# A change to a kernel

A Trainium2 kernel in raw Bass for eight cores. Each change is traced through the code before it is run; then its result is given, and at the end why.

## The inputs

From the reference program:

~~~python
D_MODEL = 1024
BATCH = 8
SEQ = 2048
DEPTH = 4
DEC_BATCH = 128
DEC_SEQ = 4
PAST_LEN = 16384
PAGE_SIZE = 128
N_MIXERS = 2
N_CONV = (DEPTH + 1) // 2
N_POOL = DEPTH // 2
CONV_W = 3
POOL_WINDOWS = (2, 4, 8, 16)
N_POOL_GROUPS = len(POOL_WINDOWS)
POOL_GROUP = D_MODEL // N_POOL_GROUPS
POOL_HIST = max(POOL_WINDOWS) - 1
D_FF = 2816
N_NORMS = 6
EPS = 1e-6
kernel_name = "macaron_conv_pool_hybrid_step"
def setup_inputs(seed: int = 0) -> dict:
    key = jax.random.key(seed)
    ks = jax.random.split(key, 14)
    f32 = jnp.float32
    nrm = lambda k, shape, sc: jax.random.normal(k, shape, f32) * sc
    return {
        "x_prompt": nrm(ks[0], (BATCH, SEQ, D_MODEL), 1.0),
        "x_sample": nrm(ks[1], (DEC_BATCH, DEC_SEQ, D_MODEL), 1.0),
        "state_conv": nrm(ks[2], (N_CONV, DEC_BATCH, CONV_W - 1, D_MODEL), 1.0),
        "state_pool": nrm(ks[3], (N_POOL, DEC_BATCH, POOL_HIST, D_MODEL), 1.0),
        "norm_gains": 1.0 + nrm(ks[4], (DEPTH, N_NORMS, D_MODEL), 0.1),
        "ffn_w_gate": nrm(ks[5], (DEPTH, 2, D_MODEL, D_FF), D_MODEL ** -0.5),
        "ffn_w_up": nrm(ks[6], (DEPTH, 2, D_MODEL, D_FF), D_MODEL ** -0.5),
        "ffn_w_down": nrm(ks[7], (DEPTH, 2, D_FF, D_MODEL), D_FF ** -0.5),
        "conv_w_in": nrm(ks[8], (N_CONV, D_MODEL, 3 * D_MODEL), D_MODEL ** -0.5),
        "conv_kernel": nrm(ks[9], (N_CONV, CONV_W, D_MODEL), CONV_W ** -0.5),
        "conv_w_out": nrm(ks[10], (N_CONV, D_MODEL, D_MODEL), D_MODEL ** -0.5),
        "pool_w_group": nrm(ks[11], (N_POOL, N_POOL_GROUPS, POOL_GROUP, POOL_GROUP), POOL_GROUP ** -0.5),
        "pool_scale": 1.0 + nrm(ks[12], (N_POOL, D_MODEL), 0.1),
    }
~~~

## The kernel

This version passes the check below. Parts that the changes do not touch are left out, as marked.

~~~python
import heapq
import numpy as np
import concourse.bass as bass
import concourse.mybir as mybir
from concourse.bass_utils import run_bass_kernel_spmd
F32 = mybir.dt.float32
BF16 = mybir.dt.bfloat16
AF = mybir.ActivationFunctionType
ALU = mybir.AluOpType
AX = mybir.AxisListType
D = 1024
NCH = 8
NFC = 22
G0 = 16
NPR = 1024
NSS = 8
NTOK = 1056
TS = 352
NTILE = 3
NPASS = 2
PAD = 16
ACW = PAD + TS
EPS = 1e-6
# ... lines 24 to 32 stand in the diff
def c_act(n, sb=False):
    return 0.172 + 0.000833 * n + (0.022 if sb else 0.0)
# ... lines 35 to 41 stand in the diff
class Sched:
    def __init__(self, nc):
        self.nc = nc
        self.ops = []
        self.lastw = {}
        self.readers = {}
        self.sem = {n: nc.alloc_semaphore("s_" + n) for n in ("pe", "act", "dve", "pool")}
# ... lines 49 to 62 left out
    def op(self, eng, fns, cost, reads=(), writes=(), vts=(), prio=0, margin=0.0, dma=None, nbytes=0,
           tbl=None, final=False, wvt=False):
        o = Op()
        o.idx = len(self.ops)
        o.eng = eng
        o.fns = fns if isinstance(fns, list) else [fns]
        o.cost = cost
        o.prio = (prio, o.idx)
        o.margin = margin
        o.tbl = tbl
        o.final = final
        o.dma = (self.dma_sem(dma), nbytes) if dma else None
        deps = {}
        def dep(d, kind):
            if d is not None and d is not o:
                if deps.get(d.idx, "war") == "war":
                    deps[d.idx] = kind
        for r in reads:
            dep(self.lastw.get(r), "raw")
        for w in writes:
            dep(self.lastw.get(w), "waw")
            for q in self.readers.get(w, ()):
                dep(q, "war")
        for r in reads:
            self.readers.setdefault(r, []).append(o)
        for w in writes:
            self.lastw[w] = o
            self.readers[w] = []
        o.valloc = []
        o.vuse = list(vts)
        for v in vts:
            if not self.vt_ops[v]:
# ... lines 95 to 101 stand in the diff
        o.ndep = len(deps)
        for d in deps:
            self.ops[d].succ.append(o)
        o.ready = 0.0
        o.end = None
        o.bank = None
        self.ops.append(o)
# ... lines 109 to 121 left out
    def deadlines(self):
# ... lines 123 to 128 left out
        for o in reversed(self.glob):
            d = due.get(o.idx, t + 50.0)
            end = d + o.cost
            for q in o.succ:
                end = min(end, late[q.idx] - (0.0 if q.eng == o.eng else LAT[o.eng]) - q.margin)
            for i in self.after.get(o.idx, ()):
                end = min(end, late[i] - LAT[o.eng])
# ... lines 136 to 151 left out
    def run(self):
# ... lines 153 to 157 left out
        self.after = {}
# ... lines 159 to 182 left out
        while done < n:
            best = None
            for e in engs:
# ... lines 186 to 191 left out
                while a:
                    pr, i = a[0]
                    o = ops[i]
                    if o.valloc:
# ... lines 196 to 199 left out
                        st = max(free[e], max(banks[b]["t"] for b in bk))
                    else:
                        st = free[e]
# ... lines 203 to 235 left out
            st, e, i, ina = best
# ... lines 237 to 351 left out
    def emit(self, streams, finals):
# ... lines 353 to 355 left out
        class FirstWait:
# ... lines 357 to 359 left out
            def __getattr__(self, name):
# ... lines 361 to 363 left out
                def g(*a, **k):
                    ins = attr(*a, **k)
                    if self._pend is not None and hasattr(ins, "_wait_ge"):
                        s_, v_ = self._pend
                        self._pend = None
                        ins._wait_ge(s_, v_)
# ... lines 370 to 380 left out
        with nc.Block() as block:
# ... lines 382 to 394 left out
            def _(h):
                replay("sp", h)
                for s, v in finals.items():
                    h.wait_ge(sem(s), v)
def build_program():
    nc = bass.Bass("TRN2", target_bir_lowering=False)
    S = Sched(nc)
    TW = NCH * TS
    x_in = nc.dram_tensor("x_in", [NPASS, NTILE, 128, TW], F32, kind="ExternalInput").ap()
    sconv = nc.dram_tensor("sconv", [2, NPASS, 128, NCH * 16], F32, kind="ExternalInput").ap()
    spool = nc.dram_tensor("spool", [2, NPASS, 128, NCH * NSS * 19], F32, kind="ExternalInput").ap()
# ... lines 406 to 410 left out
    params_d = nc.dram_tensor("params", [128, 256], F32, kind="ExternalInput").ap()
    y_o = nc.dram_tensor("y_o", [NPASS, NTILE, 128, TW], F32, kind="ExternalOutput").ap()
    cs_p = nc.dram_tensor("cs_p", [2, 128, NCH * 2], F32, kind="ExternalOutput").ap()
    cs_s = nc.dram_tensor("cs_s", [2, NPASS, 128, NCH * 16], F32, kind="ExternalOutput").ap()
    ps_p = nc.dram_tensor("ps_p", [2, 128, NCH * PAD], F32, kind="ExternalOutput").ap()
    ps_s = nc.dram_tensor("ps_s", [2, NPASS, 128, NCH * NSS * 19], F32, kind="ExternalOutput").ap()
    sb = nc.alloc_sbuf_tensor
    x = [sb(f"x{t}", [128, NCH, TS], F32) for t in range(NTILE)]
    h = [sb(f"h{t}", [128, NCH, TS], BF16) for t in range(NTILE)]
    accb = [sb(f"acc{t}", [128, NCH, ACW], F32) for t in range(NTILE + 1)]
# ... lines 421 to 427 stand in the diff
        return f, w, [("h", t, c) if own else ("sqp", c) for c in range(NCH)]
# ... lines 429 to 435 stand in the diff
    tiny = sb("tiny", [128, 1], F32)
    invc = sb("invc", [128, 4, PAD], F32)
    chist = sb("chist", [128, NCH, 16], F32)
    csamp = sb("csamp", [128, NCH, 16], F32)
    convh = sb("convh", [128, 2, NCH, 2], F32)
    poolh = sb("poolh", [128, 2, NCH, PAD], F32)
    pinit = sb("pinit", [128, 4], F32)
    tmpf = sb("tmpf", [128, 2, PAD], F32)
    wins = sb("wins", [128, 2, 64], F32)
    SCR = 2368
    scr = sb("scr", [128, SCR], F32)
# ... lines 447 to 449 left out
    SPW = NCH * NSS * 19
    winb = [scr[:, SPW + i * 368:SPW + (i + 1) * 368] for i in range(3)]
    CONV_KEYS = [("z", i, k) for i in range(3) for k in ("h", "m", "s", "sh")] + [("tb", i) for i in range(3)]
    POOL_KEYS = ["S0", "S1"] + [("win", i) for i in range(3)]
    banks = [nc.alloc_psum_tensor(f"ps{i}", [128, 512], F32) for i in range(NBANK)]
    def B(v):
        return banks[S.vbank[v]]
# ... lines 457 to 463 stand in the diff
             writes=[("x", 0, c) for c in (2 * i, 2 * i + 1)], dma=f"xs{i}", nbytes=2 * TS * 512, prio=-3)
    S.op("dve", lambda v: v.memset(ones_bf[:], 1.0), 0.2, writes=["ones"])
    S.op("dve", lambda v: v.memset(epst[:], EPS), 0.1, writes=["eps"])
    S.op("dve", lambda v: v.memset(convh[:], 0.0), 0.1, writes=[("convh", 0), ("convh", 1)])
    S.op("dve", lambda v: v.memset(poolh[:], 0.0), 0.3, writes=[("poolh", 0), ("poolh", 1)])
    for g in range(4):
        w = 2 << g
        S.op("pool", lambda v, g=g, w=w: v.memset(invc[:, g, :], 1.0 / w), 0.1, writes=[("invc", g)], prio=-3)
        for i in range(min(w - 1, 15)):
            S.op("pool", lambda v, g=g, i=i: v.memset(invc[:, g, i:i + 1], 1.0 / (i + 1)), 0.1, writes=[("invc", g)], prio=-3)
    gv = params[:, 0:192].rearrange("p (l n c) -> p l n c", l=NLAYER, n=6)
    for n in (1, 5):
# ... lines 476 to 484 stand in the diff
        st["ru"] = (u0 + n) % RG
        k = min(n, RG - u0)
        for i, u, k in ((0, u0, k), (k, 0, n - k)):
            if k:
                S.op("pool", lambda g_, i=i, u=u, k=k: g_.dma_start(out=ring[:, u:u + k, :].rearrange("p a b -> p (a b)"),
                                                                    in_=src[:, i * 256:(i + k) * 256]),
                     0.55, reads=st["behind"], writes=[("ru", u + a) for a in range(k)], dma=f"ring{st['ld'] % 28}", nbytes=k * 65536, prio=-1)
                st["ld"] += 1
# ... lines 493 to 496 left out
    def rk(units, b0, b1):
        return [("ru", u) for u in units[b0 // 2:(b1 + 1) // 2]]
    def role(a, new):
        ks = {"acc": [("acc", a, c) for c in range(NCH)] + [("ah", a)], "g0": [("g0", a, jj) for jj in range(G0)],
              "gc": [("gc", a, u, c) for u in range(2) for c in range(NCH)]}
        S.claim(ks[new], [k for r in ks if r != new for k in ks[r]])
    def piece(n, f, reads, v, vts):
        for b0 in range(0, n, PIECE):
            b1 = min(n, b0 + PIECE)
            def fo(pe, b0=b0, b1=b1):
                for b in range(b0, b1):
                    mm = f(pe, b, b == 0, b == n - 1)
# ... lines 509 to 520 stand in the diff
        def ones_mm(src, lo, hi, first, last, ks):
            def f(pe):
                for c in range(lo, hi):
                    mm = pe.matmul(B(v)[:, 0:TS], lhsT=ones_bf[:], rhs=src[:, c, :], start=(first and c == lo), stop=(last and c == hi - 1))
                return mm
            S.op("pe", f, (hi - lo) * MM, reads=["ones"] + ks, vts=[v], prio=P_STAT, margin=0.6)
        def add(dst, i0, i1, n, reads, writes):
            S.op("dve", lambda v_: v_.tensor_tensor(out=dst, in0=room[:, i0:i0 + n, :], in1=room[:, i1:i1 + n, :], op=ALU.add),
                 c_dve(n * TS), reads=reads, writes=writes, prio=P_CH, margin=0.1)
        if m == 8:
            for c0 in range(0, NCH, step):
                cs = list(range(c0, c0 + step))
# ... lines 533 to 539 stand in the diff
            add(room[:, 0:2, :], 0, 2, 2, fk(0, 4), fk(0, 2))
            srcs(range(4, 6), room[:, 2:4, :], [fk(2, 3), fk(3, 4)])
            add(room[:, 0:2, :], 0, 2, 2, fk(0, 4), fk(0, 2))
            srcs(range(6, 8), room[:, 2:4, :], [fk(2, 3), fk(3, 4)])
            if m == 2:
                add(sqs[q][:], 0, 2, 2, fk(0, 4), qk)
            else:
                add(room[:, 0:2, :], 0, 2, 2, fk(0, 4), fk(0, 2))
                add(sqs[q][:, 0:1, :], 0, 1, 1, fk(0, 2), qk)
            ones_mm(sqs[q], 0, m, True, True, qk)
        stat_finish(t, v)
    def sq_wide(t, src, key, off):
        def s(cs, out, oks):
            c0, n = cs[0], len(cs)
            S.op("act", lambda a: a.activation(out=out[:, 0:n, :], in_=src[:, c0:c0 + n, off:off + TS], func=AF.Square),
                 c_act(n * TS, True), reads=[(key, t, c) for c in cs], writes=sum(oks[0:n], []), prio=P_CH, margin=0.1)
        return s
    def bank_out(t, dc, v, gain, out, oks, sqscale=None, fin=False):
# ... lines 558 to 564 stand in the diff
        S.op("act", lambda a: a.activation(out=accb[a_][:, dc, PAD:ACW], in_=B(v)[:, 0:TS], func=AF.Copy, scale=params[:, gain:gain + 1]),
# ... lines 566 to 584 stand in the diff
        for hf in range(2):
            o = 4 * hf
            ak = [("acc", a_, o + i) for i in range(4)]
            xk = [("x", t, o + i) for i in range(4)]
            S.op("dve", lambda v, o=o: v.tensor_tensor(out=A[:, o:o + 4, PAD:ACW], in0=A[:, o:o + 4, PAD:ACW], in1=r4, op=ALU.mult),
                 c_dve(4 * TS), reads=ak + [("rr", b)], writes=ak, prio=P_CH, margin=0.1)
            S.op("dve", lambda v, o=o: v.tensor_tensor(out=x[t][:, o:o + 4, :], in0=x[t][:, o:o + 4, :],
# ... lines 592 to 598 stand in the diff
        for o, n in ((0, 3), (3, 3), (6, 2)):
            rn = bass.AP(rr[b][:].tensor, rr[b][:].offset, [list(rr[b][:].ap[0]), [0, n], [1, TS]])
            ak = [("acc", a_, o + i) for i in range(n)]
            xk = [("x", t, o + i) for i in range(n)]
            S.op("dve", lambda v, o=o, n=n, rn=rn: v.tensor_tensor(out=A[:, o:o + n, PAD:ACW], in0=A[:, o:o + n, PAD:ACW], in1=rn, op=ALU.mult),
                 c_dve(n * TS), reads=ak + [("rr", b)] + order, writes=ak, prio=P_CH)
            S.op("dve", lambda v, o=o, n=n: v.tensor_tensor(out=x[t][:, o:o + n, :], in0=x[t][:, o:o + n, :], in1=A[:, o:o + n, PAD:ACW], op=ALU.add),
                 c_dve(n * TS), reads=ak + xk, writes=xk, prio=P_CH)
            order = xk
            S.op("sp", lambda e, o=o, n=n: e.dma_start(out=y_o[p, t][:, o * TS:(o + n) * TS],
                                                       in_=x[t][:, o:o + n, :].rearrange("p a b -> p (a b)")), 0.06,
                 reads=xk, dma=f"yl{o}", nbytes=n * TS * 512, final=True)
    later = []
    def gview(t, u, jj):
        a_ = cur[t]
        if jj < G0:
            return accw[a_][:, jj * TS:(jj + 1) * TS], ("g0", a_, jj)
        return gt[u][:, jj - G0, :], ("g", u, jj - G0)
    def ffn_ab(t, u, jj, slot, k1=False):
        q = st["q"] % 3
        st["q"] += 1
        va, vb = S.vt(), S.vt()
        for v, o in ((va, 0), (vb, 8)):
            def fa(pe, v=v, o=o):
                for k in range(NCH):
                    mm = pe.matmul(B(v)[:, 0:TS], lhsT=blk(slot, o + k), rhs=h[t][:, k, :],
                                   start=(k == 0), stop=(k == NCH - 1))
                return mm
            if k1:
# ... lines 628 to 634 stand in the diff
             c_act(TS), writes=[("sa", q)], vts=[va], prio=P_EV, tbl="silu")
        gv_, gk = gview(t, u, jj)
        S.op("dve", lambda v_: v_.tensor_tensor(out=gv_, in0=B(vb)[:, 0:TS], in1=sa[q][:], op=ALU.mult),
             c_dve(TS), reads=[("sa", q)], writes=[gk], vts=[vb], prio=P_EV)
    def ffn_down(t, u, gains, wds, m, fin):
        gs = [gview(t, u, jj) for jj in range(NFC)]
        cur[t], cur[NTILE] = cur[NTILE], cur[t]
        role(cur[t], "acc")
        def half(cs, out, oks):
            for i, dc in enumerate(cs):
                v = S.vt()
                def f1(pe, b, s_, e_, v=v, dc=dc):
                    return pe.matmul(B(v)[:, 0:TS], lhsT=blk(wds[dc], b), rhs=gs[b][0], start=s_, stop=e_)
                piece(NFC, f1, lambda b0, b1, dc=dc: [g[1] for g in gs[b0:b1]] + rk(wds[dc], b0, b1), v, [v])
                bank_out(t, dc, v, gains + dc, out[:, i, :], oks[i], fin=fin)
        norm_stats(t, half, m, step=1 if fin else 4)
# ... lines 651 to 653 left out
    NWARM = 34
    def first_half():
        S.op("act", lambda a: a.activation(out=tiny[:], in_=epst[:], func=AF.Ln), 0.2, reads=["eps"], writes=["tiny"], prio=-3, tbl="lnexp")
        wv = S.vt()
        for i in range(NWARM):
            def wf(pe):
                for _ in range(4):
# ... lines 661 to 671 stand in the diff
                ffn_ab(0, 0, k, slots[k], k == 0)
            if k >= LEAD:
                ffn_ab(1, 0, k - LEAD, slots[k - LEAD], k == LEAD)
        for jj in range(G0):
            ffn_ab(2, 0, jj, slots[jj])
    def ffn(f, finish, m, first=False, extra=None):
        l, n = f // 2, 1 + 4 * (f % 2)
        if first:
            first_half()
            st["ord"] = 1
        else:
            slots = [load_ab(f, jj) for jj in range(G0)]
# ... lines 684 to 690 stand in the diff
        wds = [load_w(wd[f, dc], NFC // 2) for dc in range(NCH)]
        if extra is not None:
            extra()
        for t in range(NTILE):
            u = st["u"] % 2
            st["u"] += 1
            for jj in range(G0, NFC):
                ffn_ab(t, u, jj, slots[jj - G0])
            fin = f == 2 * NLAYER - 1 and m(t) == 8
            if fin:
                S.op("act", lambda a: a.activation(out=tiny[:], in_=epst[:], func=AF.Ln), 0.2, reads=["eps", ("sa", (st["q"] - 1) % 3)],
                     writes=["tiny"], prio=P_EV, tbl="lnexp")
            ffn_down(t, u, gcol(l, n, 0), wds, m(t), fin)
            while later:
                later.pop(0)()
            finish(t)
    def s6(ap):
        return ap.rearrange("p (s k) -> p s k", k=6)
    def s4(ap):
        return ap.rearrange("p (s k) -> p s k", k=4)
    def conv_tile(j, p, t, slots, wos, finish):
        last = p == NPASS - 1
        kcol = lambda k, c: 192 + (j * 3 + k) * 8 + c
        u = st["u"] % 2
        st["u"] += 1
        smp = t == NTILE - 1
        npr = NPR - 2 * TS if smp else TS
        W = npr + (48 if smp else 0)
        sp_ = cur[NTILE]
        def gc(c):
            return accw[sp_][:, (u * NCH + c) * TS:(u * NCH + c + 1) * TS]
        for c in range(NCH):
            iz = st["z"] % 3
            st["z"] += 1
            q = st["q"] % 3
            st["q"] += 1
# ... lines 727 to 744 left out
            if smp:
# ... lines 746 to 748 left out
                S.op("pool", lambda g_, z=z, c=c, npr=npr: g_.tensor_copy(
                    out=s6(z[:, 2 + npr:2 + npr + 48])[:, :, 0:2], in_=chist[:, c, :].rearrange("p (s k) -> p s k", k=2)),
                    0.2, reads=["chist"], writes=[("z", iz, "sh")], prio=P_EV)
                S.op("pool", lambda g_, z=z, c=c, npr=npr: g_.tensor_copy(
                    out=csamp[:, c, :].rearrange("p (s k) -> p s k", k=2), in_=s6(z[:, 2 + npr:2 + npr + 48])[:, :, 4:6]),
                    0.2, reads=zk, writes=[("csamp", c)], prio=P_EV)
            S.op("pool", lambda g_, z=z, c=c, npr=npr: g_.tensor_copy(out=convh[:, j, c, :], in_=z[:, npr:npr + 2]), 0.2,
                 reads=zk, writes=[("convh", j, c)], prio=P_EV)
            k0, k1, k2 = kcol(0, c), kcol(1, c), kcol(2, c)
            S.op("act", lambda a, z=z, t_=t_, W=W, k0=k0: a.activation(out=t_[:, 0:W], in_=z[:, 0:W], func=AF.Copy,
                                                                    scale=params[:, k0:k0 + 1]), c_act(W, True) + 0.09,
                 reads=zk + ["params"], writes=[("tb", iz)], prio=P_EV)
            for kk, off in ((k1, 1), (k2, 2)):
                S.op("dve", lambda v_, z=z, t_=t_, W=W, kk=kk, off=off: v_.scalar_tensor_tensor(
                    out=t_[:, 0:W], in0=z[:, off:off + W], scalar=params[:, kk:kk + 1], in1=t_[:, 0:W],
                    op0=ALU.mult, op1=ALU.add), c_dve(W), reads=zk + [("tb", iz)], writes=[("tb", iz)], prio=P_EV)
            S.op("dve", lambda v_, t_=t_, vb=vb, npr=npr, u=u, c=c: v_.tensor_tensor(
                out=gc(c)[:, 0:npr], in0=B(vb)[:, 0:npr], in1=t_[:, 0:npr], op=ALU.mult), c_dve(npr),
                reads=[("tb", iz)], writes=[("gc", sp_, u, c)], vts=[vb], prio=P_EV)
            if smp:
                S.op("dve", lambda v_, t_=t_, vb=vb, npr=npr, u=u, c=c: v_.tensor_tensor(
                    out=s4(gc(c)[:, npr:TS]), in0=s4(B(vb)[:, npr:TS]), in1=s6(t_[:, npr + 2:npr + 50])[:, :, 0:4], op=ALU.mult),
                    0.2, reads=[("tb", iz)], writes=[("gc", sp_, u, c)], vts=[vb], prio=P_EV)
        if smp:
            S.op("sp", lambda e: e.dma_start(out=cs_s[j, p], in_=csamp[:].rearrange("p a b -> p (a b)")), 0.06,
                 reads=[("csamp", c) for c in range(NCH)], dma="cs_s", nbytes=65536, final=True)
            if last:
                S.op("sp", lambda e: e.dma_start(out=cs_p[j], in_=convh[:, j].rearrange("p a b -> p (a b)")), 0.06,
                     reads=[("convh", j, c) for c in range(NCH)], dma="cs_p", nbytes=8192, final=True)
        def half(cs, out, oks):
            for i, dc in enumerate(cs):
                v = S.vt()
                def fw(pe, v=v, dc=dc):
                    for cc in range(NCH):
                        mm = pe.matmul(B(v)[:, 0:TS], lhsT=blk(wos[dc], cc), rhs=gc(cc),
                                       start=(cc == 0), stop=(cc == NCH - 1))
                    return mm
                gk = [("gc", sp_, u, cc) for cc in range(NCH)]
                S.op("pe", fw, NCH * MM, reads=gk + rk(wos[dc], 0, 8), vts=[v])
                bank_out(t, dc, v, gcol(2 * j, 3, dc), out[:, i, :], oks[i])
        norm_stats(t, half, M1)
        finish(t)
    def conv_mixer(l, p, finish):
# ... lines 792 to 798 stand in the diff
        role(cur[NTILE], "gc")
        for t in range(NTILE):
            conv_tile(j, p, t, slots, wos, finish)
    def pool_prep(l, p):
        j = l // 2
        S.claim(POOL_KEYS, CONV_KEYS)
        S.op("sp", lambda e: e.dma_start(out=scr[:, 0:SPW], in_=spool[j, p]), 0.06,
             writes=["S0", "S1"],
             dma="spool", nbytes=SPW * 512)
    def pool_tile(l, p, t, wpool, finish):
        j = l // 2
        last = p == NPASS - 1
        smp = t == NTILE - 1
        npr = NPR - 2 * TS if smp else TS
        a_ = cur[t]
        A = accb[a_]
        Sv = scr[:, 0:SPW].rearrange("p (a b) -> p a b", b=19)
        S.op("act", lambda a: a.activation(out=A[:, :, 0:PAD], in_=poolh[:, j], func=AF.Copy), 0.35,
             reads=[("poolh", j)], writes=[("ah", a_)], prio=P_CH)
        S.op("act", lambda a: a.activation(out=poolh[:, j], in_=A[:, :, npr:npr + PAD], func=AF.Copy), 0.35,
             reads=[("acc", a_, c) for c in range(NCH)], writes=[("poolh", j)], prio=P_CH)
        if smp:
            S.op("act", lambda a: a.activation(
                out=scr[:, 0:SPW].rearrange("p (c s k) -> p c s k", c=NCH, k=19)[:, :, :, 15:19],
                in_=A[:, :, PAD + npr:ACW].rearrange("p c (s k) -> p c s k", k=4), func=AF.Copy),
                 0.5, reads=[("acc", a_, c) for c in range(NCH)] + ["S0"], writes=["S1"], prio=P_CH)
            S.op("sp", lambda e: e.dma_start(out=ps_s[j, p], in_=scr[:, 0:SPW]), 0.06, reads=["S0", "S1"], dma="ps_s",
                 nbytes=SPW * 512, final=True)
            if last:
                S.op("sp", lambda e: e.dma_start(out=ps_p[j], in_=poolh[:, j].rearrange("p a b -> p (a b)")), 0.06,
                     reads=[("poolh", j)], dma="ps_p", nbytes=65536, final=True)
        for g in range(4):
            w = 2 << g
            if g >= 2:
                S.op("dve", lambda v_, g=g, w=w: v_.tensor_reduce(out=pinit[:, 2 * g - 4:2 * g - 2], in_=A[:, 2 * g:2 * g + 2, PAD - w:PAD],
# ... lines 834 to 847 stand in the diff
                    w2 = winb[k2_]
                    S.op("pool", lambda v_, w2=w2, c=c: v_.tensor_tensor(out=w2[:, 0:npr + 2], in0=A[:, c, PAD - 2:PAD + npr],
                                                                         in1=A[:, c, PAD - 3:PAD - 1 + npr], op=ALU.add),
                         c_pool(npr), reads=uk, writes=[("win", k2_)], prio=P_CH)
                    S.op("pool", lambda v_, w2=w2, win=win: v_.tensor_tensor(out=win[:, 0:npr], in0=w2[:, 2:2 + npr],
                                                                             in1=w2[:, 0:npr], op=ALU.add),
                         c_pool(npr), reads=[("win", k2_)], writes=[("win", k)], prio=P_CH)
                else:
# ... lines 856 to 862 stand in the diff
                    out=h[t][:, c, o0:npr], in0=win[:, o0:npr], scalar=1.0 / w, in1=A[:, c, PAD + o0:PAD + npr],
                    op0=ALU.mult, op1=ALU.subtract), c_dve(npr), reads=uk + [("win", k)], writes=[("h", t, c)],
                    prio=P_CH, margin=0.1)
                if first:
                    S.op("dve", lambda v_, win=win, g=g, c=c: v_.tensor_tensor(out=tmpf[:, c % 2, :], in0=win[:, 0:PAD], in1=invc[:, g, :], op=ALU.mult),
                         0.2, reads=[("win", k), ("invc", g)], writes=[("tmpf", c % 2)], prio=P_CH)
                    S.op("dve", lambda v_, c=c: v_.tensor_tensor(out=h[t][:, c, 0:PAD], in0=tmpf[:, c % 2, :], in1=A[:, c, PAD:2 * PAD], op=ALU.subtract),
                         0.2, reads=[("tmpf", c % 2)] + uk, writes=[("h", t, c)], prio=P_CH)
            if smp:
                a0 = scr[:, g * 2 * NSS * 19:(g + 1) * 2 * NSS * 19]
                S.op("dve", lambda v_, g=g, w=w, a0=a0: v_.tensor_reduce(
                    out=wins[:, g % 2, :].rearrange("p (a b) -> p a b", b=4), in_=win_view(a0, w), axis=AX.X, op=ALU.add),
# ... lines 875 to 880 stand in the diff
                        reads=[("wins", g % 2), "S0", "S1"], writes=[("h", t, c)], prio=P_CH)
        def half(cs, out, oks):
            for i, dc in enumerate(cs):
                v = S.vt()
                g = dc // 2
                def fp(pe, v=v, dc=dc, g=g):
                    for cc in range(2):
                        o_ = (g * 2 + cc) * 2 + dc % 2
                        mm = pe.matmul(B(v)[:, 0:TS], lhsT=blk(wpool, o_), rhs=h[t][:, 2 * g + cc, :], start=(cc == 0), stop=(cc == 1))
# ... lines 890 to 897 stand in the diff
        return bass.AP(base.tensor, base.offset, [list(base.ap[0]), [19, 2 * NSS], [1, 4], [1, w]])
    def load_x(p, t, eng, parts, behind=(), prio=-2):
        n = NCH // parts
        for i in range(parts):
            S.op(eng, lambda e, i=i: e.dma_start(out=x[t][:, n * i:n * i + n, :].rearrange("p a b -> p (a b)"),
                                                 in_=x_in[p, t][:, n * i * TS:(i + 1) * n * TS]), 0.55 if eng == "pool" else 0.06, reads=behind,
                 writes=[("x", t, c) for c in range(n * i, n * i + n)], dma=f"x{eng}{t}{i}", nbytes=n * TS * 512, prio=(prio if behind else -1) if eng == "pool" else 0)
    def store_y(p, t):
        for hf in range(2):
            S.op("sp", lambda e, hf=hf: e.dma_start(out=y_o[p, t][:, hf * 4 * TS:(hf + 1) * 4 * TS],
                                                    in_=x[t][:, 4 * hf:4 * hf + 4, :].rearrange("p a b -> p (a b)")), 0.06,
                 reads=[("x", t, c) for c in range(4 * hf, 4 * hf + 4)], dma=f"y{t}{hf}", nbytes=4 * TS * 512, final=True)
    for p in range(NPASS):
        for l in range(NLAYER):
            conv = l % 2 == 0
            if not conv:
                pool_prep(l, p)
# ... lines 915 to 926 stand in the diff
                    return
                postnorm(t)
                if l + 1 < NLAYER:
                    prenorm(l + 1, 0, t, M1)
                else:
                    store_y(p, t)
# ... lines 933 to 939 stand in the diff
                conv_mixer(l, p, fin2)
            last = p == NPASS - 1 and l == NLAYER - 1
            ffn(2 * l + 1, fin3, lambda t, last=last: 8 if last and t == NTILE - 1 else M1)
    S.plan(PLAN)
    S.finish()
    nc._sched = S
# ... lines 946 to 966 left out
def make_inputs(x_prompt, x_sample, state_conv, state_pool, norm_gains, ffn_w_gate, ffn_w_up, ffn_w_down,
# ... lines 968 to 971 left out
    shared["params"] = build_params(f(norm_gains), f(conv_kernel), f(pool_scale))
    in_maps = []
    for i in range(N_CORES):
        xin = np.empty((NPASS, NTILE, 128, NCH, TS), np.float32)
        sc = np.empty((2, NPASS, 128, NCH, NSS, 2), np.float32)
        sp = np.zeros((2, NPASS, 128, NCH, NSS, 19), np.float32)
        for p in range(NPASS):
            b0 = i * 16 + p * NSS
            tok = np.concatenate([x_prompt[i, p * NPR:(p + 1) * NPR], x_sample[b0:b0 + NSS].reshape(NSS * 4, D)], 0)
# ... lines 981 to 1014 left out
~~~

## The check

Each version is built for the chip and then run in the instruction-level simulator with its race detector on. The run must end, and the outputs must be finite and agree with the reference within bounds. A version can fail by a data race, a semaphore race, a deadlock, NaN or inf, wrong values, a read of memory that it has not written, or a refusal by the build. The simulator fills memory that was never written with NaN and refuses most reads of bytes that still belong to an earlier tile.

## Change 1, to the kernel above

~~~diff
--- before.py
+++ after.py
@@ -24,9 +24,12 @@
 N_CORES = 8
 PLAN = 4
 PIECE = 11
-M1, MP1, MP2, MP3, MP4 = 1, 8, 8, 8, 1
+M1 = 1
+MP = ((8, 8, 8), (8, 8, 8), (8, 8, 8), (1, 1, 1))
+WIDE = ((0, 0, 0), (0, 0, 0))
+COPY = (0, 0, 0)
 NLAYER = 4
-RG = 150
+RG = 149
 NBANK = 8
 LAT = {"pe": 0.22, "act": 0.10, "dve": 0.10, "pool": 0.12, "sp": 0.05}
 MM = 0.1490
@@ -35,7 +38,7 @@
 def c_dve(n):
     return 0.150 + 0.001042 * n
 def c_pool(n):
-    return 0.190 + 0.00217 * n
+    return 0.200 + 0.0023 * n
 class Op:
     __slots__ = ("eng", "fns", "cost", "prio", "deps", "succ", "ndep", "ready", "end", "dma", "valloc",
                  "vuse", "bank", "margin", "tbl", "tok", "final", "idx", "clock", "deps0", "key")
@@ -95,7 +98,8 @@
                 o.valloc.append(v)
             else:
                 for q in self.vt_ops[v]:
-                    dep(q, "raw" if q.eng == "pe" or wvt else "war")
+                    if wvt or q.eng == "pe" or q.eng != eng:
+                        dep(q, "raw" if q.eng == "pe" or wvt else "war")
             self.vt_ops[v].append(o)
         o.deps = deps
         o.succ = []
@@ -421,7 +425,7 @@
     accw = [a[:].rearrange("p a b -> p (a b)").bitcast(BF16) for a in accb]
     cur = list(range(NTILE)) + [NTILE]
     sqp = sb("sqp", [128, 4, TS], F32)
-    sqs = [sb(f"sqs{i}", [128, 2, TS], BF16) for i in range(2)]
+    sqs = [sb(f"sqs{i}", [128, 1, TS], BF16) for i in range(3)]
     def sq_room(t, own):
         f = h[t][:].rearrange("p a b -> p (a b)").bitcast(F32).rearrange("p (a b) -> p a b", b=TS) if own else sqp[:]
         w = h[t][:] if own else sqp[:].rearrange("p a b -> p (a b)").bitcast(BF16).rearrange("p (a b) -> p a b", b=TS)
@@ -429,7 +433,7 @@
     gt = [sb(f"gt{i}", [128, NFC - G0, TS], BF16) for i in range(2)]
     ring = sb("ring", [128, RG, 256], BF16)
     sa = [sb(f"sa{i}", [128, TS], F32) for i in range(3)]
-    rr = [sb(f"rr{i}", [128, TS], F32) for i in range(2)]
+    rr = [sb(f"rr{i}", [128, TS], F32) for i in range(NTILE)]
     params = sb("params_sb", [128, 272], F32)
     ones_bf = sb("ones_bf", [128, 128], BF16)
     epst = sb("epst", [128, 1], F32)
@@ -457,7 +461,7 @@
     def gcol(l, n, c):
         return (l * 6 + n) * 8 + c
     P_STAT, P_EV, P_CH = -2, 0, 1
-    S.op("sp", lambda e: e.dma_start(out=params[:, 0:256], in_=params_d), 0.43, writes=["params0"], dma="params", nbytes=131072)
+    S.op("sp", lambda e: e.dma_start(out=params[:, 0:256], in_=params_d), 0.43, writes=["params0"], dma="params", nbytes=131072, prio=-4)
     for i in range(4):
         S.op("sp", lambda e, i=i: e.dma_start(out=x[0][:, 2 * i:2 * i + 2, :].rearrange("p a b -> p (a b)"),
                                               in_=x_in[0, 0][:, 2 * i * TS:(2 * i + 2) * TS]), 0.43,
@@ -476,9 +480,11 @@
         S.op("dve", lambda v, n=n: v.tensor_scalar(out=gv[:, :, n, :], in0=gv[:, :, n, :], scalar1=0.5, scalar2=None, op0=ALU.mult),
              0.2, reads=["params0"], writes=["params"])
     for j in range(2):
+        S.op("dve", lambda v, j=j: v.tensor_scalar(out=params[:, 240 + j * 8:242 + j * 8], in0=params[:, 240 + j * 8:242 + j * 8], scalar1=0.5,
+                                                   scalar2=None, op0=ALU.mult), 0.1, reads=["params0"], writes=["params"])
         S.op("dve", lambda v, j=j: v.tensor_tensor(out=params[:, 256 + j * 8:264 + j * 8], in0=params[:, 240 + j * 8:248 + j * 8],
-                                                   in1=gv[:, 2 * j + 1, 3, :], op=ALU.mult), 0.2, reads=["params0"], writes=["params"])
-    st = {"ru": 0, "ld": 0, "q": 0, "u": 0, "z": 0, "w": 0, "sqs": 0, "behind": [("x", 0, 2)], "ord": 1}
+                                                   in1=gv[:, 2 * j + 1, 3, :], op=ALU.mult), 0.2, reads=["params", "params0"], writes=["params"])
+    st = {"ru": 0, "ld": 0, "q": 0, "u": 0, "z": 0, "w": 0, "sqs": 0, "behind": [("invc", g) for g in range(4)], "ord": 1}
     def load_w(src, n):
         u0 = st["ru"]
         units = [(u0 + i) % RG for i in range(n)]
@@ -509,12 +515,12 @@
                 return mm
             S.op("pe", fo, (b1 - b0) * MM, reads=reads(b0, b1), vts=[v])
     def stat_finish(t, v):
-        b = t % 2
+        b = t
         S.op("act", [lambda a: a.activation(out=B(v)[:, 0:TS], in_=B(v)[:, 0:TS], func=AF.Ln, scale=1.0 / D, bias=epst[:, 0:1]),
                      lambda a: a.activation(out=rr[b][:], in_=B(v)[:, 0:TS], func=AF.Exp, scale=-0.5)],
              2 * c_act(TS) + 0.15, reads=["eps"], writes=[("rr", b)], vts=[v], prio=P_CH, margin=0.2, tbl="lnexp", wvt=True)
     def norm_stats(t, srcs, m, own=True, step=4):
-        b = t % 2
+        b = t
         v = S.vt(stat=True)
         room, room8, keys = sq_room(t, own)
         fk = lambda lo, hi: keys[2 * lo:2 * hi]
@@ -533,7 +539,7 @@
                 srcs(cs, room8[:, c0:c0 + step, :], [[keys[c]] for c in cs])
                 ones_mm(room8, c0, c0 + step, c0 == 0, c0 + step == NCH, [keys[c] for c in cs])
         else:
-            q = st["sqs"] % 2
+            q = st["sqs"] % 3
             st["sqs"] += 1
             qk = [("sqs", q)]
             srcs(range(4), room, [fk(i, i + 1) for i in range(4)])
@@ -558,7 +564,8 @@
         sc = dict(scale=params[:, sqscale:sqscale + 1]) if sqscale is not None else {}
         a_ = cur[t]
         if fin:
-            S.op("act", lambda a: a.activation(out=out, in_=B(v)[:, 0:TS], func=AF.Square), c_act(TS), writes=oks, vts=[v], prio=P_EV)
+            S.op("act", lambda a: a.activation(out=out, in_=B(v)[:, 0:TS], func=AF.Square, **sc), c_act(TS) + (0.09 if sc else 0.0),
+                 reads=["params"] if sc else [], writes=oks, vts=[v], prio=P_EV)
             S.op("dve", lambda d: d.tensor_scalar(out=accb[a_][:, dc, PAD:ACW], in0=B(v)[:, 0:TS], scalar1=params[:, gain:gain + 1], scalar2=None,
                                                   op0=ALU.mult), c_dve(TS), reads=["params"], writes=[("acc", a_, dc)], vts=[v], prio=P_EV)
             return
@@ -566,19 +573,31 @@
              c_act(TS) + 0.09, reads=["params"], writes=[("acc", a_, dc)], vts=[v], prio=P_EV)
         S.op("act", lambda a: a.activation(out=out, in_=B(v)[:, 0:TS], func=AF.Square, **sc),
              c_act(TS) + (0.09 if sc else 0.0), reads=["params"], writes=oks, vts=[v], prio=P_EV)
-    def prenorm(l, n, t, m, to_u=False, step=4):
-        b = t % 2
+    def prenorm(l, n, t, m, to_u=False, step=4, wide=False):
+        b = t
         norm_stats(t, sq_wide(t, x[t], "x", 0), m, step=step)
         a_ = cur[t]
+        if wide:
+            for c in range(NCH):
+                g = gcol(l, n, c)
+                S.op("act", lambda a, c=c, g=g: a.activation(out=accb[a_][:, c, PAD:ACW], in_=x[t][:, c, :], func=AF.Copy, scale=params[:, g:g + 1]),
+                     c_act(TS, True) + 0.07, reads=["params", ("x", t, c)], writes=[("acc", a_, c)], prio=P_CH, margin=0.1)
+            r4 = bass.AP(rr[b][:].tensor, rr[b][:].offset, [list(rr[b][:].ap[0]), [0, 4], [1, TS]])
+            for o in (0, 4):
+                dst = accb[a_][:, o:o + 4, PAD:ACW] if to_u else h[t][:, o:o + 4, :]
+                S.op("dve", lambda v, o=o, dst=dst: v.tensor_tensor(out=dst, in0=accb[a_][:, o:o + 4, PAD:ACW], in1=r4, op=ALU.mult),
+                     c_dve(4 * TS), reads=[("acc", a_, c) for c in range(o, o + 4)] + [("rr", b)],
+                     writes=[("acc", a_, c) if to_u else ("h", t, c) for c in range(o, o + 4)], prio=P_CH, margin=0.1)
+            return
         for c in range(NCH):
             g = gcol(l, n, c)
             dst = accb[a_][:, c, PAD:ACW] if to_u else h[t][:, c, :]
             S.op("dve", lambda v, c=c, g=g, dst=dst: v.scalar_tensor_tensor(
                 out=dst, in0=x[t][:, c, :], scalar=params[:, g:g + 1], in1=rr[b][:], op0=ALU.mult, op1=ALU.mult),
-                c_dve(TS) + 0.02, reads=[("x", t, c), ("rr", b), "params"], writes=[("acc", a_, c) if to_u else ("h", t, c)],
+                c_dve(TS) + (0.18 if to_u else 0.06), reads=[("x", t, c), ("rr", b), "params"], writes=[("acc", a_, c) if to_u else ("h", t, c)],
                 prio=P_CH, margin=0.1)
     def postnorm(t):
-        b = t % 2
+        b = t
         a_ = cur[t]
         A = accb[a_]
         r4 = bass.AP(rr[b][:].tensor, rr[b][:].offset, [list(rr[b][:].ap[0]), [0, 4], [1, TS]])
@@ -592,7 +611,7 @@
                                                        in1=A[:, o:o + 4, PAD:ACW], op=ALU.add),
                  c_dve(4 * TS), reads=ak + xk, writes=xk, prio=P_CH, margin=0.1)
     def last_out(p, t):
-        b = t % 2
+        b = t
         a_ = cur[t]
         A = accb[a_]
         order = []
@@ -628,7 +647,7 @@
                 for k in range(NCH):
                     S.op("pe", lambda pe, v=v, o=o, k=k: pe.matmul(B(v)[:, 0:TS], lhsT=blk(slot, o + k), rhs=h[t][:, k, :],
                                                                    start=(k == 0), stop=(k == NCH - 1)),
-                         MM, reads=[("h", t, k)] + rk(slot, o + k, o + k + 1), vts=[v])
+                         MM, reads=[("h", t, k)] + rk(slot, o + k, o + k + 1), writes=["main_order"] if st["ord"] else [], vts=[v])
                 continue
             S.op("pe", fa, NCH * MM, reads=[("h", t, k) for k in range(NCH)] + rk(slot, o, o + 8), writes=["main_order"] if st["ord"] else [], vts=[v])
         S.op("act", lambda a: a.activation(out=sa[q][:], in_=B(va)[:, 0:TS], func=AF.Silu),
@@ -661,11 +680,11 @@
                     mm = pe.matmul(B(wv)[:, 0:128], lhsT=ones_bf[:], rhs=ones_bf[:], start=True, stop=True)
                 return mm
             S.op("pe", wf, 0.36, reads=["ones"], vts=[wv], prio=20)
-        load_x(0, 1, "pool", 4, [("x", 0, 2)])
+        load_x(0, 1, "pool", 2, st["behind"])
         slots = [load_w(wab[0, 0][:, 0:1024], 4) + load_w(wab[0, 0][:, 1024:2048], 4)] + [load_ab(0, jj) for jj in range(1, G0)]
-        load_x(0, 2, "pool", 2, [("x", 0, 2)], -1)
+        load_x(0, 2, "pool", 2, st["behind"], -1)
         prenorm(0, 0, 0, 8, step=2)
-        prenorm(0, 0, 1, 8, step=2)
+        prenorm(0, 0, 1, 8, step=4)
         prenorm(0, 0, 2, M1)
         for k in range(G0 + LEAD):
             if k < G0:
@@ -684,7 +703,7 @@
             for t in range(NTILE):
                 role(cur[t], "g0")
                 for jj in range(G0):
-                    ffn_ab(t, 0, jj, slots[jj])
+                    ffn_ab(t, 0, jj, slots[jj], jj == 0 and f % 2 == 1)
                 while later:
                     later.pop(0)()
         slots = [load_ab(f, jj) for jj in range(G0, NFC)]
@@ -792,7 +811,7 @@
         j = l // 2
         last = p == NPASS - 1
         S.claim(CONV_KEYS, POOL_KEYS)
-        S.op("sp", lambda e: e.dma_start(out=chist[:].rearrange("p a b -> p (a b)"), in_=sconv[j, p]), 0.06,
+        S.op("sp", lambda e: e.dma_start(out=chist[:].rearrange("p a b -> p (a b)"), in_=sconv[j, p]), 0.06, reads=[("x", 1, 7)] if p == j == 0 else [],
              writes=["chist"], dma="chist", nbytes=65536)
         slots = [load_w(wci[j, c], 12) for c in range(NCH)]
         wos = [load_w(wco[j, dc], 4) for dc in range(NCH)]
@@ -834,14 +853,20 @@
                                                                  axis=AX.X, op=ALU.add), 0.2,
                      reads=[("ah", a_)], writes=[("pinit", g)], prio=P_CH)
             for c in (2 * g, 2 * g + 1):
-                k = st["w"] % 3
-                st["w"] += 1
-                win = winb[k]
+                if g:
+                    k = st["w"] % 3
+                    st["w"] += 1
+                    win = winb[k]
                 uk = [("acc", a_, c), ("ah", a_)]
                 if g == 0:
-                    S.op("pool", lambda v_, win=win, c=c: v_.tensor_tensor(out=win[:, 0:npr], in0=A[:, c, PAD:PAD + npr],
-                                                                           in1=A[:, c, PAD - 1:PAD - 1 + npr], op=ALU.add),
-                         c_pool(npr), reads=uk, writes=[("win", k)], prio=P_CH)
+                    S.op("pool", lambda v_, c=c: v_.tensor_tensor(out=h[t][:, c, 0:npr], in0=A[:, c, PAD - 1:PAD - 1 + npr],
+                                                                  in1=A[:, c, PAD:PAD + npr], op=ALU.subtract),
+                         c_pool(npr), reads=uk, writes=[("h", t, c)], prio=P_CH)
+                    if p == 0 and t == 0:
+                        S.op("pool", lambda v_, c=c: v_.tensor_tensor(out=h[t][:, c, 0:1], in0=A[:, c, PAD:PAD + 1],
+                                                                      in1=A[:, c, PAD:PAD + 1], op=ALU.subtract),
+                             0.2, reads=uk, writes=[("h", t, c)], prio=P_CH)
+                    continue
                 elif g == 1:
                     k2_ = st["w"] % 3
                     st["w"] += 1
@@ -856,7 +881,7 @@
                     S.op("dve", lambda v_, win=win, c=c, w=w: v_.tensor_tensor_scan(
                         out=win[:, 0:npr], data0=A[:, c, PAD:PAD + npr], data1=A[:, c, PAD - w:PAD - w + npr],
                         initial=pinit[:, c - 4:c - 3], op0=ALU.add, op1=ALU.subtract),
-                        0.15 + 0.0021 * npr, reads=uk + [("pinit", g)], writes=[("win", k)], prio=P_CH)
+                        0.15 + 0.0024 * npr, reads=uk + [("pinit", g)], writes=[("win", k)], prio=P_CH)
                 first = p == 0 and t == 0
                 o0 = PAD if first else 0
                 S.op("dve", lambda v_, win=win, c=c, w=w, o0=o0: v_.scalar_tensor_tensor(
@@ -875,6 +900,12 @@
                     0.15 + 0.00105 * 64 * w, reads=["S0", "S1"], writes=[("wins", g % 2)], prio=P_CH)
                 for cc in range(2):
                     c = 2 * g + cc
+                    if g == 0:
+                        S.op("dve", lambda v_, w=w, c=c, cc=cc: v_.scalar_tensor_tensor(
+                            out=s4(h[t][:, c, npr:TS]), in0=Sv[:, c * NSS:(c + 1) * NSS, 15:19], scalar=-2.0,
+                            in1=s4(wins[:, 0, cc * 32:cc * 32 + 32]), op0=ALU.mult, op1=ALU.add), 0.2,
+                            reads=[("wins", 0), "S0", "S1"], writes=[("h", t, c)], prio=P_CH)
+                        continue
                     S.op("dve", lambda v_, g=g, w=w, c=c, cc=cc: v_.scalar_tensor_tensor(
                         out=s4(h[t][:, c, npr:TS]), in0=s4(wins[:, g % 2, cc * 32:cc * 32 + 32]), scalar=1.0 / w,
                         in1=Sv[:, c * NSS:(c + 1) * NSS, 15:19], op0=ALU.mult, op1=ALU.subtract), 0.2,
@@ -890,8 +921,8 @@
                     return mm
                 hk = [("h", t, 2 * g), ("h", t, 2 * g + 1)]
                 S.op("pe", fp, 2 * MM, reads=hk + rk(wpool, g * 4, g * 4 + 4), writes=["pool_order"], vts=[v], prio=P_STAT, margin=0.6)
-                bank_out(t, dc, v, 256 + j * 8 + dc, out[:, i, :], oks[i], 240 + j * 8 + dc)
-        norm_stats(t, half, MP3, own=False)
+                bank_out(t, dc, v, 256 + j * 8 + dc, out[:, i, :], oks[i], 240 + j * 8 + dc, fin=COPY[t])
+        norm_stats(t, half, MP[2][t], own=False)
         finish(t)
     def win_view(a0, w):
         base = a0[:, 15 - w + 1:15 - w + 2]
@@ -915,12 +946,12 @@
             wpool = []
             def fin1(t, l=l, p=p, conv=conv, wpool=wpool):
                 postnorm(t)
-                prenorm(l, 2, t, M1 if conv else MP2, to_u=not conv)
+                prenorm(l, 2, t, M1 if conv else MP[1][t], to_u=not conv, wide=not conv and WIDE[0][t])
                 if not conv:
                     pool_tile(l, p, t, wpool, fin2)
             def fin2(t, l=l, conv=conv):
                 postnorm(t)
-                prenorm(l, 4, t, M1 if conv else MP4)
+                prenorm(l, 4, t, M1 if conv else MP[3][t], wide=not conv and WIDE[1][t])
             def fin3(t, l=l, p=p):
                 if p == NPASS - 1 and l == NLAYER - 1 and t == NTILE - 1:
                     last_out(p, t)
@@ -933,7 +964,7 @@
                     if p + 1 < NPASS:
                         load_x(p + 1, t, "sp", 2)
                         later.append(lambda t=t: prenorm(0, 0, t, M1))
-            ffn(2 * l, fin1, lambda t, conv=conv: M1 if conv else MP1, p == 0 and l == 0,
+            ffn(2 * l, fin1, lambda t, conv=conv: M1 if conv else MP[0][t], p == 0 and l == 0,
                 None if conv else lambda l=l, wpool=wpool: wpool.extend(load_w(wpl[l // 2], 8)))
             st["behind"] = []
             if conv:
~~~

### Trace

1. The hunks, in order.
- Constants: `MP`, `WIDE`, `COPY` tables; `RG` 150 to 149.
- `c_pool`: cost only.
- `Sched.op`: the bank dependency is dropped for same-engine non-PE pairs without `wvt`.
- `sqs`: 2×[128,2,TS] becomes 3×[128,1,TS]; `q = st["sqs"] % 3`.
- `rr`: 2 becomes 3 buffers; `b = t` in five functions.
- params DMA `prio=-4`.
- New halving of `params[:, 240+j*8:242+j*8]`; `st["behind"]` becomes the `invc` keys.
- `bank_out` fin branch gains `**sc`; `prenorm` gains `wide`.
- k1 matmuls write `main_order`; `ffn` sets k1 for `jj == 0 and f % 2 == 1`.
- `first_half`: `load_x(0,1)` in 2 parts, `step=4`.
- `chist` DMA reads `("x",1,7)`.
- Pool group 0 is written straight into `h`, prompt and sample columns; scan cost changed.
- Call sites use `MP`, `COPY`, `WIDE`.

2. Constants. `MP[0..3][t]` is 8, 8, 8, 1 for every t, equal to the old `MP1..MP4`. `WIDE` is all 0, so the `wide` block is never traced. `COPY[t]` is 0, so the pool's `bank_out` takes the non-fin branch. The only fin caller is `ffn_down`, with `sqscale=None`, so `sc` is empty and `reads=[]`: the same instruction as before.

3. SBUF space per partition. `sqs`: 2×2×352×2 = 2816 B becomes 3×352×2 = 2112 B (−704). `rr`: +1408 B. `ring`: −512 B. Net +192 B. Total in bytes: x 33792, h 16896, accb 47104, sqp 5632, sqs 2112, gt 8448, ring 76288, sa 4224, rr 4224, params 1088, ones 256, epst and tiny 8, invc 256, chist and csamp 1024, convh 128, poolh 1024, pinit 16, tmpf 128, wins 512, scr 9472: 212632 B. The Trainium skill, "SBUF — State Buffer", gives about 208 KiB usable, about 212,800 B. The margin is about 200 B. Rounding each tensor to 32 B adds 28+28+16 B plus nothing for `sqs` (704 = 22×32); rounding to 64 B stays near 170 B. It fits unless left-out lines allocate more; lines 447 to 449 are not printed.

4. Is the one-row `sqs` overrun? The `m == 2` branch adds two rows into `sqs[q][:]`, but m is only 1 or 8. For m = 1: `add(sqs[q][:, 0:1, :], 0, 1, 1, ...)` and `ones_mm(sqs[q], 0, m, ...)` reads `src[:, 0, :]`. q runs 0, 1, 2, 0, keyed `("sqs", q)`. `rr[t]` for t = 0, 1, 2 is keyed `("rr", b)` at the writer `stat_finish` and at all readers.

5. The ring at 149. The second half of an FFN holds 6 gate/up slots (8 units each by the jj = 0 load, 48) and 8×11 = 88 down units, plus 8 for `wpool`: 144 ≤ 149, all read by later tiles. First half 16×8 = 128; conv 96+32 = 128. Are the `wpool` units overwritten before `pool_tile` is traced? `pool_tile` runs inside `fin1`, before the next `ffn` traces loads, so the next write of `("ru", u)` takes a WAR edge from those matmuls. A wrapping load splits by `k = min(n, RG - u0)`, and `blk` takes a list of units.

6. The dropped bank edges. Users per virtual bank: `va` has PE then one ACT read; `vb` has PE then DVE. In `bank_out` the ACT Copy and ACT Square both read `B(v)`; in conv two DVE multiplies read `B(vb)`. These pairs lose a "war" edge. Both members only read the bank and write different SBUF keys (`acc` against `oks`; the two `gc` writes keep their WAW key). Each keeps "raw" on the PE ops through `q.eng == "pe"`. The Trainium skill, "PSUM — Partial Sum Buffer", describes the collision between different engines on one bank, and `q.eng != eng` keeps that edge, as in fin's ACT then DVE. The one PSUM writer outside PE that is printed, `stat_finish`, has `wvt=True` and is the last user of v. Does bank release still wait for both readers? The release code and conv lines 727 to 744 are left out; both ops remain in `vt_ops[v]`.

7. Params ordering. Traced DVE chain, all writing "params": halve n=1, halve n=5, halve 240:242, product j=0, halve 248:250, product j=1. The product now reads "params", giving a raw edge on the halving just before it. The halving reads "params0", a raw edge on the DMA. Later readers of "params" depend on the last writer, which sits at the end of the WAW/RAW chain. Columns 240:256 lie inside the DMA's 0:256.

8. Group 0 arithmetic, w = 2. Old: (prev+cur)/2 − cur = 0.5·(prev − cur). New: `in0=A[PAD-1..]`, `in1=A[PAD..]`, subtract: prev − cur, twice the old. Sample columns: `Sv·(-2.0) + wins` = prev − cur, also twice. `fp` uses g = dc // 2, so channels 0, 1 feed dc 0, 1 only. Scale columns 240+8j+{0,1} are halved, and both `sqscale` (240+8j+dc) and the gain product (256+8j+dc) carry the half. First token: old invc[0][0] = 1 with zero history gave cur − cur = 0; the new op writes A − A = 0 in column 0. Old columns 1..15 used 1/2, matching the new general form. A factor 2 is exact in bf16.

9. Ordering of the Pool writes into `h`. Key `("h", t, c)`: earlier readers are the `ones_mm` of `prenorm(l,2)`, which uses `h[t]` as room; WAR edges follow from the key. Reads `uk` cover the `acc` column and `("ah", a_)` for column PAD−1 = 15, written by the ACT copy from `poolh`, zeroed at start. The column-0 rewrite is a Pool WAW on the same partitions with a "waw" edge; whether that edge becomes a same-engine semaphore wait is in left-out lines. The `continue` leaves the c loop only, so `if smp:` still fills columns 320:352; other tiles have npr = 352. SBUF fp32 inputs with bf16 output on GpSimd touch no PSUM; the Trainium skill does not say that such a cast is refused, and it describes the elementwise path as fp32.

10. Startup. `st["behind"]` reads `("invc", g)`, written by Pool memsets traced earlier: no cycle. `load_x(0,1,"pool",2)` writes channels 0..3 and 4..7, matching `step=4`. `("x",1,7)` in the `chist` DMA is an added raw edge on an earlier DVE writer; that DMA touches no `x` bytes.

11. k1 for odd f: eight single matmuls per bank, `start=(k == 0)`, each chained by the bank edge and now `main_order`, so banks are still taken in traced order. In `first_half`, `st["ord"]` starts at 1 unless left-out lines clear it; all edges point backward in trace order either way.

12. Weighing. No fault follows from the printed lines. The riskiest new accesses are the unordered same-engine bank reads, closed by `q.eng == "pe"` keeping each reader behind the matmul, and the Pool writes into `h`, closed by `writes=[("h", t, c)]`. Residual risks: the space margin of about 200 B and the unseen release code. The forecast is a pass.

Verdict before the run: it passes the check (chance of passing: 77 in 100).

### Result

The version passed the check. It also gave the right result on a Trainium2 chip.

## Why change 1 passed

A near version failed with a data race:

~~~text
PsumBankConflict: PSUM bank conflict (core 0): Activation READ(ps5) and the earlier DVE READ(ps5) both use PSUM bank 5, partitions 0-31, and nothing orders them: the earlier instruction is DVE instruction #3043 and engine Activation is only synchronized with DVE instructions through #3042.
[cut]
~~~

From that version to this one:

~~~diff
--- before.py
+++ after.py
@@ -26,6 +26,6 @@
 PIECE = 11
 M1 = 1
-MP = ((1, 1, 1), (8, 8, 8), (1, 1, 1), (1, 1, 8))
-WIDE = ((0, 1, 0), (0, 1, 0))
+MP = ((8, 8, 8), (8, 8, 8), (8, 8, 8), (1, 1, 1))
+WIDE = ((0, 0, 0), (0, 0, 0))
 COPY = (0, 0, 0)
 NLAYER = 4
@@ -99,6 +99,6 @@
             else:
                 for q in self.vt_ops[v]:
-                    if wvt or q.eng == "pe":
-                        dep(q, "raw")
+                    if wvt or q.eng == "pe" or q.eng != eng:
+                        dep(q, "raw" if q.eng == "pe" or wvt else "war")
             self.vt_ops[v].append(o)
         o.deps = deps
~~~

The fragile place is the bank edge in `Sched.op`. The change drops an edge only where both users of a virtual bank sit on one non-PE engine without `wvt`; `or q.eng != eng` keeps every cross-engine edge.

The near version had `if wvt or q.eng == "pe":`, so a reader waited for the matmuls and for no other reader. `MP` and `WIDE` differ too; by the printed code they change the schedule but put no second engine on a bank. The printed place where ACT and DVE share one `v` is the `fin` branch of `bank_out`: ACT `Square` and DVE `tensor_scalar` both read `B(v)[:, 0:TS]` and write different keys (`oks`, `("acc", a_, dc)`). That is likely the pair in the message, "Activation READ(ps5) and the earlier DVE READ(ps5)"; with no edge the scheduler may place the DVE read first. The message names no source line, and part of the conv code is not printed.

The rule comes from the message and from the Trainium skill, "PSUM — Partial Sum Buffer", which agree: two different engines on one bank and quadrant collide, read against read included. Here the DVE read takes a "war" edge on the ACT read, as in the original kernel's unconditional loop. The printed same-engine pairs that lost their edge only read, and each keeps "raw" on the matmuls. The near version on a chip: not run.

The trace in hindsight. The forecast was right; step 6 decided it, naming `q.eng != eng` and fin's ACT/DVE pair, the clause whose absence gave the conflict. On recount the total 212632 B and a margin of about 200 B hold. Steps 3, 6, 9 and 11 rested on left-out lines (lines 447 to 449, bank release, same-engine semaphores, `st["ord"]`); step 5 took 8 units per slot from the jj = 0 load and assumed the unprinted `blk`. The build settles that the space fits. The correct chip result shows that GpSimd's bf16 write into `h` works. The detector's silence covers bank release and the Pool column-0 rewrite for this schedule.

To carry over. When a hand-written scheduler's PSUM bank dependencies are thinned, list every user of each bank by engine and check that any two different engines keep an edge, read against read included.
